# A change to a kernel

A Trainium2 kernel in Tile for eight cores. Each change is traced through the code before it is run; then its result is given, and at the end why.

## The inputs

From the reference program:

~~~python
D_MODEL = 2048
BATCH = 1
SEQ = 256
DEPTH = 1
SSD_HEADS = 32
SSD_HEAD_DIM = 64
SSD_WIDTH = SSD_HEADS * SSD_HEAD_DIM
SSD_GROUPS = 8
SSD_STATE = 128
SSD_CONV = 4
SSD_CHUNK = 128
SSD_XBC = SSD_WIDTH + 2 * SSD_GROUPS * SSD_STATE
SSD_NORM_EPS = 1e-5
S5_GROUP_CH = 16
S5_GROUPS = 64
S5_WIDTH = S5_GROUPS * S5_GROUP_CH
S5_STATE = 64
RWKV_HEADS = 16
RWKV_HEAD_DIM = 64
RWKV_WIDTH = RWKV_HEADS * RWKV_HEAD_DIM
RWKV_LORA = 64
RWKV_LNX_EPS = 64e-5
N_BRANCHES = 3
COL_SIZES = (SSD_WIDTH, SSD_XBC, SSD_HEADS, S5_WIDTH, S5_WIDTH, 4 * RWKV_WIDTH, RWKV_LORA, RWKV_LORA, N_BRANCHES * D_MODEL)
IN_COLS = sum(COL_SIZES)
DEEPNORM_ALPHA = (2 * DEPTH) ** 0.25
DEEPNORM_BETA = (8 * DEPTH) ** -0.25
LN_EPS = 1e-5
kernel_name = 'hybrid_ssd_s5_rwkv7_gated_deepnorm'
~~~

The reference program's inputs, by name, type and shape, before any split over the cores:

~~~text
x: bfloat16 [1, 256, 2048]
w_in: bfloat16 [1, 2048, 18592]
ssd_conv_w: bfloat16 [1, 4, 4096]
ssd_conv_b: bfloat16 [1, 4096]
ssd_dt_bias: bfloat16 [1, 32]
ssd_a_log: bfloat16 [1, 32]
ssd_d: bfloat16 [1, 32]
ssd_norm_w: bfloat16 [1, 2048]
s5_lambda_re: bfloat16 [1, 64, 64]
s5_lambda_im: bfloat16 [1, 64, 64]
s5_log_dt: bfloat16 [1, 64]
s5_b_re: bfloat16 [1, 64, 64, 16]
s5_b_im: bfloat16 [1, 64, 64, 16]
s5_c_re: bfloat16 [1, 64, 16, 64]
s5_c_im: bfloat16 [1, 64, 16, 64]
s5_d: bfloat16 [1, 1024]
s5_w_glu: bfloat16 [1, 1024, 1024]
s5_b_glu: bfloat16 [1, 1024]
rwkv_mu: bfloat16 [1, 4, 1024]
rwkv_mu_lora: bfloat16 [1, 2, 64]
rwkv_w0: bfloat16 [1, 1024]
rwkv_w2: bfloat16 [1, 64, 1024]
rwkv_a0: bfloat16 [1, 1024]
rwkv_a2: bfloat16 [1, 64, 1024]
rwkv_k_k: bfloat16 [1, 1024]
rwkv_k_a: bfloat16 [1, 1024]
rwkv_r_k: bfloat16 [1, 16, 64]
rwkv_lnx_w: bfloat16 [1, 1024]
rwkv_lnx_b: bfloat16 [1, 1024]
gate_b: bfloat16 [1, 3, 2048]
w_branch_a: bfloat16 [1, 2048, 2048]
w_branch_b: bfloat16 [1, 1024, 2048]
w_branch_c: bfloat16 [1, 1024, 2048]
w_out: bfloat16 [1, 2048, 2048]
ln_g: bfloat16 [1, 2048]
ln_b: bfloat16 [1, 2048]
~~~

## The kernel

This version passes the check below. Parts that the changes do not touch are left out, as marked.

~~~python
import numpy as np
import ml_dtypes
from concourse import mybir
import concourse.bass as bass
BF = mybir.dt.bfloat16
F32 = mybir.dt.float32
ACT = mybir.ActivationFunctionType
ALU = mybir.AluOpType
ADD, MUL, SUB, MAX, MIN, POW = ALU.add, ALU.mult, ALU.subtract, ALU.max, ALU.min, ALU.pow
OFF_Z, OFF_X, OFF_B, OFF_C, OFF_DT = 0, 2048, 4096, 5120, 6144
OFF_U, OFF_ZB, OFF_R, OFF_LORA, OFF_G = 6176, 7200, 8224, 12320, 12448
ALPHA = 2.0 ** 0.25
NW4 = 14
ALL = ("core_a", "core_b", "hbm")
def input_shard_spec():
    return {
        "ssd_dt_bias": (None, ALL), "ssd_a_log": (None, ALL), "ssd_d": (None, ALL),
        "ssd_norm_w": (None, ALL),
        "s5_lambda_re": (None, ALL, None), "s5_lambda_im": (None, ALL, None), "s5_log_dt": (None, ALL),
        "s5_b_re": (None, ALL, None, None), "s5_b_im": (None, ALL, None, None),
        "s5_c_re": (None, ALL, None, None), "s5_c_im": (None, ALL, None, None),
        "s5_d": (None, ALL), "s5_w_glu": (None, None, ALL), "s5_b_glu": (None, ALL),
        "rwkv_mu": (None, None, ALL), "rwkv_w0": (None, ALL), "rwkv_w2": (None, None, ALL),
        "rwkv_a0": (None, ALL), "rwkv_a2": (None, None, ALL), "rwkv_k_k": (None, ALL),
        "rwkv_k_a": (None, ALL), "rwkv_r_k": (None, ALL, None),
        "rwkv_lnx_w": (None, ALL), "rwkv_lnx_b": (None, ALL),
        "gate_b": (None, None, ALL),
        "w_branch_a": (None, None, ALL), "w_branch_b": (None, None, ALL), "w_branch_c": (None, None, ALL),
        "w_out": (None, None, ALL), "ln_g": (None, ALL), "ln_b": (None, ALL),
    }
def _masks():
    i = np.arange(128)[:, None]
    j = np.arange(128)[None, :]
    b64 = (i // 64) == (j // 64)
    b8 = (i // 8) == (j // 8)
    m = {}
    m["ident"] = i == j
    m["m8T"] = b8 & (i < j)
    m["m8"] = b8 & (j < i)
    m["mpp"] = b64 & ~b8 & (j < i)
    m["sT"] = b64 & (i < j)
    m["iT"] = b64 & (i <= j)
    m["tri"] = i <= j
    m["ones"] = np.ones((128, 128))
    m["strict"] = i > j
    m["b64"] = b64
    m["iota"] = np.broadcast_to(np.arange(256), (128, 256))
    g8 = np.arange(8)[None, None, :]
    m["bsel"] = (g8 == 2 * np.arange(4)[None, :, None] + (np.arange(128) // 64)[:, None, None]).reshape(128, 32)
    m["hsel"] = np.stack([np.arange(128) < 64, np.arange(128) >= 64], axis=1)
    names = list(m)
    at = dict(zip(names, np.cumsum([0] + [m[n].shape[1] for n in names])))
    at["end"] = sum(m[n].shape[1] for n in names)
    return at, {n: m[n].shape[1] for n in names}, np.concatenate([m[n].astype(np.float32) for n in names], axis=1).astype(ml_dtypes.bfloat16)
def kernel(tc, ins, outs):
    nc = tc.nc
    V, S, G, T, SP = nc.vector, nc.scalar, nc.gpsimd, nc.tensor, nc.sync
    pid = nc.sync.partition_id()
    pid_a = nc.gpsimd.partition_id()
    m_at, m_w, mk = _masks()
    masks_d = nc.inline_tensor(mk, name="mask_table")
    import contextlib
    with contextlib.ExitStack() as es:
        P1 = es.enter_context(tc.tile_pool(name="p1", bufs=1))
        WP = es.enter_context(tc.tile_pool(name="wp", bufs=1))
        PS = es.enter_context(tc.psum_pool(name="ps", bufs=1))
        TAGS = {}
        for tag, bufs, nms in (
                ("f1", 12, "kinv_y kinv_n yrs_y yrs_n grs_y grs_n x2_0_a x2_1_a B2_a C2_a e_n e_ex kkn kp bv du ys zc xm_f kx_f rx_f vx_f zc_f zbs_th zs2_0_th zs2_1_th x2_0_t x2_1_t B2_t C2_t tw lw cx kf kk0 kinv b2 y2 yrs yn tg grs yf yc0 zct"),
                ("hop", 20, "N8 N8T F FT Q0 S2 S2T Gm GT S4T T8T E ET Qa E2 E2T Qb E4T Qc"),
                ("t2", 7, "dar ysd vr vi ra ra2 sr si mf mf2 hf xal cbk bbk"),
                ("irb", 2, "ir0b ir1b ir2b"),
                ("t4", 2, "rt_a rt_k bu DA")):
            for n in nms.split():
                TAGS[n] = (tag, bufs)
                if tag == "hop":
                    TAGS[n + "_0"] = TAGS[n + "_1"] = (tag, bufs)
        def tl(shape, dt=BF, name="t"):
            if name in TAGS:
                tag, bufs = TAGS[name]
                return P1.tile(shape, dt, name=name, tag=tag, bufs=bufs)
            return P1.tile(shape, dt, name=name)
        def w4(shape, name):
            return WP.tile(shape, BF, name=name, tag="w4", bufs=NW4)
        PSB = {"ms": 2, "pj": 3, "rw": 3}
        def psum(kind, shape, dt=F32, bufs=None):
            kind = {"big": "ms", "rh": "rw"}.get(kind, kind)
            return PS.tile(shape, dt, name=kind, tag=kind, bufs=PSB[kind])
        big = []
        def load(out, in_, window=3):
            ins_ = SP.dma_start(out=out, in_=in_)
            if len(big) >= window:
                tc.add_manual_dep(ins_.ins, big[-window].ins.name,
                                  mybir.DependencyInfo(mybir.DependencyClass.Sync, mybir.DependencyReason.DATA),
                                  reason="load window")
            big.append(ins_)
            return ins_
        rst = tl([128, 256], F32, name="rst")
        G.memset(rst[:], 1.0)
        for c in range(4):
            G.memset(rst[:, 64 * c:64 * c + 1], 0.0)
        mt = tl([128, m_at["end"]], name="masks")
        S.dma_start(out=mt[:], in_=masks_d[:, :])
        M = {n: mt[:, m_at[n]:m_at[n] + m_w[n]] for n in m_w}
        ident = M["ident"]
        xs_ = []
        for a in range(2):
            t = w4([128, 2048], "x_sb%d" % a)
            load(out=t[:], in_=ins["x"][0][a * 128:(a + 1) * 128, :])
            xs_.append(t)
        st = tl([64, 128], name="stage")
        V.memset(st[:], 0.0)
        cw, cb_ = ins["ssd_conv_w"][0], ins["ssd_conv_b"]
        def row(eng, r0, n, src):
            eng.dma_start(out=st[r0:r0 + n, :], in_=src)
        row(S, 28, 1, ins["rwkv_mu_lora"][0].rearrange("a b -> (a b)").unsqueeze(0))
        row(S, 24, 4, ins["rwkv_mu"][0])
        for r, nme in ((29, "rwkv_w0"), (30, "rwkv_a0"), (31, "rwkv_k_k")):
            row(S, r, 1, ins[nme][:, :])
        st5 = tl([16, 128], name="stage_s5")
        V.memset(st5[:], 0.0)
        ldt2 = tl([4, 2], name="ldt2")
        dd2 = tl([2, 2], name="dd2")
        bre = tl([128, 4, 16], name="bre")
        bim = tl([128, 4, 16], name="bim")
        cre = tl([128, 64], name="cre")
        cim = tl([128, 64], name="cim")
        dtba = tl([128, 2, 4], name="dtba")
        stl = tl([64, 128], name="stage_late")
        V.memset(stl[:], 0.0)
        wl2 = tl([128, 128], name="wl2")
        def rowl(r0, n, src):
            G.dma_start(out=stl[r0:r0 + n, :], in_=src)
        G.dma_start(out=ldt2[:], in_=ins["s5_log_dt"][0].rearrange("(i g) -> i g", g=2))
        G.dma_start(out=dtba[:, 0, :], in_=ins["ssd_dt_bias"][0].partition_broadcast(128))
        G.dma_start(out=dtba[:, 1, :], in_=ins["ssd_a_log"][0].partition_broadcast(128))
        G.dma_start(out=st5[0:4, :], in_=ins["s5_lambda_re"][0].rearrange("(i g) p -> i (g p)", g=2))
        G.dma_start(out=st5[4:8, :], in_=ins["s5_lambda_im"][0].rearrange("(i g) p -> i (g p)", g=2))
        G.dma_start(out=st5[8:9, :], in_=ins["s5_d"][:, :])
        G.dma_start(out=bre[:], in_=ins["s5_b_re"][0].rearrange("(i g) p h -> (g p) i h", g=2))
        G.dma_start(out=bim[:], in_=ins["s5_b_im"][0].rearrange("(i g) p h -> (g p) i h", g=2))
        G.dma_start(out=cre[:], in_=ins["s5_c_re"][0].rearrange("g h p -> (g h) p"))
        G.dma_start(out=cim[:], in_=ins["s5_c_im"][0].rearrange("g h p -> (g h) p"))
        row(G, 32, 1, ins["rwkv_k_a"][:, :])
        row(G, 33, 1, ins["rwkv_r_k"][0].rearrange("a b -> (a b)").unsqueeze(0))
        G.dma_start(out=wl2[0:64, :], in_=ins["rwkv_w2"][0])
        G.dma_start(out=wl2[64:128, :], in_=ins["rwkv_a2"][0])
        for t in range(2):
            rowl(4 * t, 4, cw[:, bass.ds(pid_a * 256 + t * 128, 128)])
        rowl(8, 4, cw[:, bass.ds(pid_a * 128 + 2048, 128)])
        rowl(12, 4, cw[:, bass.ds(pid_a * 128 + 3072, 128)])
        rowl(16, 2, cb_[0][bass.ds(pid_a * 256, 256)].rearrange("(t c) -> t c", c=128))
        rowl(18, 1, cb_[:, bass.ds(pid_a * 128 + 2048, 128)])
        rowl(19, 1, cb_[:, bass.ds(pid_a * 128 + 3072, 128)])
        G.dma_start(out=dd2[:], in_=ins["ssd_d"][0].rearrange("(i g) -> i g", g=2))
        rowl(20, 2, ins["ssd_norm_w"][0].rearrange("(t c) -> t c", c=128))
        rowl(36, 6, ins["gate_b"][0].rearrange("b (t c) -> (b t) c", c=128))
        for r, nme in ((23, "s5_b_glu"), (34, "rwkv_lnx_w"), (35, "rwkv_lnx_b")):
            rowl(r, 1, ins[nme][:, :])
        lngb = tl([128, 2, 256], name="lngb")
        G.dma_start(out=lngb[:, 0, :], in_=ins["ln_g"][0].partition_broadcast(128))
        G.dma_start(out=lngb[:, 1, :], in_=ins["ln_b"][0].partition_broadcast(128))
        w = ins["w_in"][0]
        def wload(name, off, cols, mult, dyn=True):
            o = pid * mult + off if dyn else off
            n = 2048 // cols if cols >= 128 else 16
            ts = []
            for s in range(16 // min(n, 16)):
                t = w4([128, n, cols], name + str(s)) if cols >= 128 else tl([128, n, cols], name=name)
                load(out=t[:],
                             in_=w[s * n * 128:(s + 1) * n * 128, bass.ds(o, cols)].rearrange("(j p) c -> p j c", p=128))
                ts.append(t)
            return lambda j, c0=0, c1=cols: ts[j // n][:, j % n, c0:c1]
        w_dt = wload("w_dt", OFF_DT, 4, 4)
        w_lora = wload("w_lora", OFF_LORA, 128, 0, dyn=False)
        w_k = wload("w_k", OFF_R + 1024, 128, 128)
        w_v = wload("w_v", OFF_R + 2048, 128, 128)
# ... lines 178 to 187 left out
        w_g = [wload("w_g%d" % b, OFF_G + b * 2048, 256, 256) for b in range(3)]
        def wrows(src, nj, name):
            src = src.rearrange("(j p) c -> p j c", p=128)
            ts = []
            for s in range(nj // 8):
                t = w4([128, 8, 256], name + str(s))
                load(out=t[:], in_=src[:, s * 8:(s + 1) * 8, :])
                ts.append(t)
            return lambda j, c0=0, c1=256: ts[j // 8][:, j % 8, c0:c1]
        wbr = {nme: wrows(ins["w_branch_" + nme][0], nj, "wb" + nme) for nme, nj in (("a", 16), ("b", 8), ("c", 8))}
        wo = wrows(ins["w_out"][0], 16, "wo")
# ... lines 199 to 203 left out
        yc_all = tl([128, 8, 256], name="yc_all")
        mg_all = tl([128, 8, 512], name="mg_all")
        st_all = tl([128, 8, 8], name="st_all")
        o_all = tl([128, 8, 512], name="o_all")
        shared = [yg_all, ya_all, yb_all, yc_all, mg_all, st_all, o_all]
        cc = es.enter_context(tc.collective(replica_groups=[list(range(8))],
                                            shared_outs=[t[:] for t in shared], sems=7))
        sems = list(cc.sems)
        def bcast(k, mine):
            inc = cc.remote_dma_broadcast_einops(shared[k][:], mine, remote_sem=sems[k], repeat="R p f -> S p R f")
            cc.wait_inc(sems[k], inc, acquire=[shared[k][:]])
        LATE = (set(range(24)) - {22}) | {34, 35} | set(range(36, 42))
        prm = tl([128, 64], F32, name="prm")
        prml = tl([128, 64], F32, name="prml")
        der = tl([128, 32], F32, name="der")
        derl = tl([128, 32], F32, name="derl")
        prm5 = tl([128, 16], F32, name="prm5")
        pldt = tl([128, 4], F32, name="pldt")
        S5R = {22: 8, 42: 0, 46: 4}
        def col(r, n=1):
            if r in S5R:
                return prm5[:, S5R[r]:S5R[r] + n]
            return (prml if r in LATE else prm)[:, r:r + n]
        dcol = lambda r, n=1: (derl if r >= 9 else der)[:, r:r + n]
        def early_params():
            pst = psum("rw", [128, 64], BF)
            T.transpose(pst[:], st[:], ident[0:64, 0:64])
            V.tensor_copy(prm[:], pst[:])
            V.tensor_scalar(dcol(0, 5), col(24, 5), -1.0, 1.0, MUL, ADD)
            V.tensor_scalar(dcol(5, 2), col(29, 2), 0.5, None, MUL)
            V.tensor_scalar(dcol(7), col(32), 0.5, None, MUL)
            V.tensor_scalar(dcol(8), col(32), -0.5, 1.0, MUL, ADD)
        def late_params():
            ps_ = psum("ms", [128, 64], BF, bufs=2)
            T.transpose(ps_[:], stl[:], ident[0:64, 0:64])
            V.tensor_copy(prml[:], ps_[:])
            V.tensor_scalar(dcol(9), col(23), 0.5, None, MUL)
            V.tensor_scalar(dcol(10, 6), col(36, 6), 0.5, None, MUL)
            V.tensor_scalar(dcol(18, 2), col(20, 2), 0.5, None, MUL)
            d2b = tl([2, 2, 64], name="d2b")
            V.tensor_copy(d2b[:], dd2[:].unsqueeze(2).to_broadcast([2, 2, 64]))
            pst2 = psum("big", [128, 2], BF)
            T.transpose(pst2[:], d2b[:].rearrange("p a b -> p (a b)"), ident[0:2, 0:2])
            V.tensor_scalar(derl[:, 16:18], pst2[:], 0.5, None, MUL)
        def s5_params():
            ps_ = psum("big", [128, 16], BF)
            T.transpose(ps_[:], st5[:], ident[0:16, 0:16])
            V.tensor_copy(prm5[:], ps_[:])
            l2b = tl([4, 2, 64], name="l2b")
            V.tensor_copy(l2b[:], ldt2[:].unsqueeze(2).to_broadcast([4, 2, 64]))
            ps2 = psum("big", [128, 4], BF)
            T.transpose(ps2[:], l2b[:].rearrange("p a b -> p (a b)"), ident[0:4, 0:4])
            V.tensor_copy(pldt[:], ps2[:])
        es.enter_context(tc.manual_schedule(engines={mybir.EngineType.PE}))
        xT = tl([128, 16, 256], name="xT")
        for g4 in range(4):
            px = psum("big", [128, 4, 256], BF)
            for j in range(4):
                for a in range(2):
                    T.transpose(px[:, j, a * 128:(a + 1) * 128],
                                xs_[a][:, (g4 * 4 + j) * 128:(g4 * 4 + j + 1) * 128], ident)
            if g4 % 2:
                S.copy(xT[:, g4 * 4:g4 * 4 + 4, :], px[:])
            else:
                V.tensor_copy(xT[:, g4 * 4:g4 * 4 + 4, :], px[:])
        early_params()
        def proj(wt, ct=0):
            p = psum("pj", [128, 256])
            for j in range(16):
                T.matmul(p[:], wt(j, ct * 128, ct * 128 + 128), xT[:, j, :], start=(j == 0), stop=(j == 15))
            return p
        def act(out, in_, f=ACT.Identity, **kw):
            return S.activation(out, in_, f, **kw)
        I32 = mybir.dt.int32
        def rsqrt(x, name):
            y = tl(list(x.shape), F32, name=name + "_y")
            t = tl(list(x.shape), F32, name=name + "_n")
            V.tensor_scalar(y[:].bitcast(I32), x.bitcast(I32), 1, None, ALU.logical_shift_right)
            V.tensor_scalar(y[:].bitcast(I32), y[:].bitcast(I32), -1, 0x5f3759df, MUL, ADD)
            for k in range(2):
                V.tensor_tensor(t[:], y[:], y[:], MUL)
                V.scalar_tensor_tensor(t[:], t[:], -0.5, x, MUL, MUL)
                V.scalar_tensor_tensor(x if k else y[:], t[:], 1.5, y[:], ADD, MUL)
        def inv_root(sqs, sel, mul, add, out_kind, lo=None):
            n = sel.shape[-1]
            ps_ = psum(out_kind, [128, 2, n])
            for a in range(2):
                for k, sq in enumerate(sqs):
                    T.matmul(ps_[:, a, :], sq[:, a * 128:(a + 1) * 128], sel, start=(k == 0), stop=(k == len(sqs) - 1))
            rnm = "ir%d" % len(inv_names)
            inv_names.append(rnm)
            x = tl([128, 2, n], F32, name=rnm)
            if lo:
                V.tensor_scalar(x[:], ps_[:], mul, None, MAX)
            else:
                V.tensor_scalar(x[:], ps_[:], mul, add, MUL, ADD)
            rsqrt(x[:], rnm)
            xb = tl([128, 2, 128], F32, name=rnm + "b")
            V.tensor_copy(xb[:].rearrange("p a (n w) -> p a n w", n=n), x[:].unsqueeze(3).to_broadcast([128, 2, n, 128 // n]))
            po = psum(out_kind, [128, 256])
            for a in range(2):
                T.matmul(po[:, a * 128:(a + 1) * 128], xb[:, a, :], identf[:], start=True, stop=True)
            return po
        inv_names = []
        identf = tl([128, 128], F32, name="identf")
        V.tensor_copy(identf[:], ident)
        def shifted(wt, r, name, dt=BF):
            p = proj(wt)
            t = tl([128, 256], F32, name=name + "_f")
            act(t[:], p[:], ACT.Copy, scale=dcol(r - 24))
            o = tl([128, 256], dt, name=name)
            V.scalar_tensor_tensor(o[:, 1:256], p[:, 0:255], col(r), t[:, 1:256], MUL, ADD)
            V.tensor_copy(o[:, 0:1], t[:, 0:1])
            return o
        def silu2(p, name):
            th = tl([128, 256], F32, name=name + "_th")
            act(th[:], p, ACT.Tanh, scale=0.5)
            o = tl([128, 256], F32, name=name)
            V.scalar_tensor_tensor(o[:], th[:], 1.0, p, ADD, MUL)
            return o
        def two(name):
            return [tl([128, 2, 128], name="%s_%d" % (name, h)) for h in range(2)]
        def bc(m, n):
            return m.unsqueeze(1).to_broadcast([128, n, 128])
        def pairp(h, lt, rtile):
            p = psum("rh", [128, 2, 128])
            hs = slice(64 * h, 64 * h + 64)
            for pr in range(2):
                ts = slice(128 * pr, 128 * pr + 128)
                T.matmul(p[:, pr, :], lt[hs, ts], rtile[hs, ts], start=True, stop=True)
            return p
        def tokmaj(src):
            p = psum("rh", [128, 2, 128], BF)
            for pr in range(2):
                T.transpose(p[:, pr, :], src[:, 128 * pr:128 * pr + 128], ident)
            return p
        def hop(terms, name, eng):
            o = two(name)
            pp = psum("rh", [128, 2, 2, 128])
            for h in range(2):
                p = pp[:, h]
                for pr in range(2):
                    for k, (l, r_) in enumerate(terms):
                        T.matmul(p[:, pr, :], ident if l is None else l[h][:, pr, :], r_[h][:, pr, :],
                                 start=(k == 0), stop=(k == len(terms) - 1))
                if eng is S:
                    S.copy(o[h][:], p)
                else:
                    V.tensor_copy(o[h][:], p)
            return o
        def conv(p, tile, name):
            acc = tl([128, 256], F32, name=name + "_a")
            act(acc[:], p[:], scale=col(4 * tile + 3), bias=col(16 + tile))
            for k in (2, 1, 0):
                d = 3 - k
                V.scalar_tensor_tensor(acc[:, d:256], p[:, 0:256 - d], col(4 * tile + k), acc[:, d:256], MUL, ADD)
            th = tl([128, 256], F32, name=name + "_t")
            act(th[:], acc[:], ACT.Tanh, scale=0.5)
            o = tl([128, 256], name=name)
            V.scalar_tensor_tensor(o[:], th[:], 1.0, acc[:], ADD, MUL)
            return o
        pdt = psum("ms", [128, 2, 4], bufs=2)
        for a in range(2):
            for j in range(16):
# ... lines 368 to 371 left out
        V.scalar_tensor_tensor(dtn[:], dth[:], -1.0, dth[:], MUL, MIN)
        act(dtn[:], dtn[:], ACT.Exp)
        act(dtn[:], dtn[:], ACT.Ln, bias=1.0)
        dts = tl([128, 2, 4], F32, name="dts")
        V.scalar_tensor_tensor(dts[:], dth[:], 0.0, dtn[:], MAX, ADD)
        alog = tl([128, 4], F32, name="alog")
        act(alog[:], dtba[:, 1, :], ACT.Exp)
        da = tl([128, 2, 4], F32, name="da")
        V.scalar_tensor_tensor(da[:], dts[:], -1.0, alog[:].unsqueeze(1).to_broadcast([128, 2, 4]), MUL, MUL)
        dahl = tl([128, 2, 2, 4], name="dahl")
        V.tensor_copy(dahl[:, 0], da[:])
        V.tensor_tensor(dahl[:, 1], da[:], dahl[:, 0], SUB)
        DA = tl([128, 2, 2, 4, 128], name="DA")
        for hl in range(2):
            for t in range(2):
                V.tensor_tensor(DA[:, hl, t], bc(M["strict"], 4),
                                dahl[:, hl, t, :].unsqueeze(2).to_broadcast([128, 4, 128]), MUL)
        dar = tl([128, 2, 4, 128], name="dar")
        for hl in range(2):
            V.tensor_copy(dar[:, hl], dahl[:, hl, 1, :].unsqueeze(2).to_broadcast([128, 4, 128]))
        xm = shifted(w_lora, 28, "xm")
        act(xm[0:64, :], xm[0:64, :], ACT.Tanh)
        pw = psum("rw", [128, 256])
        T.matmul(pw[:], wl2[0:64, :], xm[0:64, :], start=True, stop=True)
        tw = tl([128, 256], F32, name="tw")
        act(tw[:], pw[:], ACT.Tanh, scale=0.5, bias=dcol(5))
        pa = psum("rw", [128, 256])
        T.matmul(pa[:], wl2[64:128, :], xm[64:128, :], start=True, stop=True)
        ta_ = tl([128, 256], F32, name="ta_")
        act(ta_[:], pa[:], ACT.Tanh, scale=0.5, bias=dcol(6))
        C1 = -0.5 * float(np.exp(-0.5))
        lw = tl([128, 256], F32, name="lw")
        V.tensor_scalar(lw[:], tw[:], C1, C1, MUL, ADD)
        cs = tl([128, 256], F32, name="cs")
        V.tensor_tensor_scan(cs[:], rst[:], lw[:], 0.0, MUL, ADD)
        ei = tl([128, 4, 65], F32, name="ei")
        V.memset(ei[:, :, 0:1], 1.0)
        e_n = tl([128, 256], F32, name="e_n")
        ch = lambda t: t.rearrange("p (c l) -> p c l", c=4)
        act(ei[:, :, 1:65], ch(cs[:]), ACT.Exp)
        act(e_n[:], cs[:], ACT.Exp, scale=-1.0)
        e_in, e_ex = ei[:, :, 1:65], ei[:, :, 0:64]
        kf = tl([128, 256], F32, name="kf")
        act(kf[:], ta_[:], scale=dcol(7), bias=dcol(8))
        s5_params()
        lre, lim, ldt = col(42, 4), col(46, 4), pldt[:]
        s5 = tl([128, 24, 4], F32, name="s5p")
        q = lambda k: s5[:, k, :]
        (DT, XX, TH, MAG, MM1, ANG, KK, RR, SN, CS, CM1, SI, LRM1, LI, DEN, QR, QI, T1, T2) = range(19)
        phi = q(19)
        S.activation(q(DT), ldt, ACT.Exp)
        V.tensor_tensor(q(XX), lre, q(DT), MUL)
        V.tensor_tensor(q(ANG), lim, q(DT), MUL)
        V.tensor_scalar(q(KK), q(ANG), float(1 / (2 * np.pi)), 12582912.0, MUL, ADD)
        V.tensor_scalar(q(KK), q(KK), 12582912.0, None, SUB)
        V.scalar_tensor_tensor(q(RR), q(KK), -6.28125, q(ANG), MUL, ADD)
        V.scalar_tensor_tensor(q(RR), q(KK), -float(2 * np.pi - 6.28125), q(RR), MUL, ADD)
        V.tensor_scalar(phi, q(RR), 0.5, None, MUL)
        V.tensor_scalar(phi, phi, -1.5707963, 1.5707963, MAX, MIN)
        S.activation(q(SN), phi, ACT.Sin)
        V.tensor_scalar(phi, phi, 1.5707963, 3.1415925, ADD, MIN)
        S.activation(q(CS), phi, ACT.Sin)
        V.scalar_tensor_tensor(q(CM1), q(SN), -2.0, q(SN), MUL, MUL)
        V.scalar_tensor_tensor(q(SI), q(SN), 2.0, q(CS), MUL, MUL)
        turn = tl([128, 4], F32, name="turn")
        V.tensor_scalar(turn[:], q(RR), float(1 / (2 * np.pi)), None, MUL)
        rt_a = tl([128, 4, 256], F32, name="rt_a")
        rt_k = tl([128, 4, 256], F32, name="rt_k")
        V.tensor_tensor(rt_a[:], M["iota"].unsqueeze(1).to_broadcast([128, 4, 256]),
                        turn[:].unsqueeze(2).to_broadcast([128, 4, 256]), MUL)
        V.tensor_scalar(rt_k[:], rt_a[:], 12582912.0, None, ADD)
        V.scalar_tensor_tensor(rt_a[:], rt_k[:], 12582912.0, rt_a[:], SUB, SUB)
        rcb = tl([128, 4, 256], name="rcb")
        rsb = tl([128, 4, 256], name="rsb")
        S.activation(rsb[:], rt_a[:], ACT.Sin, scale=-6.283185)
        S.activation(rt_k[:], rt_a[:], ACT.Sin, scale=3.1415925)
        S.activation(rt_k[:], rt_k[:], ACT.Square)
        V.tensor_scalar(rcb[:], rt_k[:], -2.0, 1.0, MUL, ADD)
        S.activation(q(TH), q(XX), ACT.Tanh, scale=0.5)
        V.tensor_scalar(q(T1), q(TH), -1.0, 1.0, MUL, ADD)
        V.reciprocal(q(T1), q(T1))
        V.scalar_tensor_tensor(q(MAG), q(TH), 1.0, q(T1), ADD, MUL)
        V.scalar_tensor_tensor(q(MM1), q(TH), 2.0, q(T1), MUL, MUL)
        V.tensor_tensor(q(T1), q(MAG), q(CM1), MUL)
        V.tensor_tensor(q(LRM1), q(T1), q(MM1), ADD)
        V.tensor_tensor(q(LI), q(MAG), q(SI), MUL)
        V.tensor_tensor(q(T1), lre, lre, MUL)
        V.tensor_tensor(q(T2), lim, lim, MUL)
        V.tensor_tensor(q(DEN), q(T1), q(T2), ADD)
        V.reciprocal(q(DEN), q(DEN))
        V.tensor_tensor(q(T1), q(LRM1), lre, MUL)
        V.tensor_tensor(q(T2), q(LI), lim, MUL)
        V.tensor_tensor(q(T1), q(T1), q(T2), ADD)
        V.tensor_tensor(q(QR), q(T1), q(DEN), MUL)
        V.tensor_tensor(q(T1), q(LI), lre, MUL)
        V.tensor_tensor(q(T2), q(LRM1), lim, MUL)
        V.tensor_tensor(q(T1), q(T1), q(T2), SUB)
        V.tensor_tensor(q(QI), q(T1), q(DEN), MUL)
        tri2 = mt[:, m_at["tri"]:m_at["tri"] + 256]
        Lm = tl([128, 4, 384], name="Lm")
        for h in range(4):
            p = psum("ms", [128, 384], bufs=2)
            for cols, t, rhs, rest in ((slice(0, 128), 0, M["tri"], False), (slice(128, 256), 0, M["ones"], True),
                                       (slice(256, 384), 1, M["tri"], False)):
                terms = [(DA[:, hl, t, h, :], rhs) for hl in range(2)]
                if rest:
                    terms += [(dar[:, hl, h, :], M["tri"]) for hl in range(2)]
                for k, (l, r_) in enumerate(terms):
                    T.matmul(p[:, cols], l, r_, start=(k == 0), stop=(k == len(terms) - 1))
            act(Lm[:, h, :], p[:], ACT.Exp)
        kx = shifted(w_k, 25, "kx")
        kk0 = tl([128, 256], F32, name="kk0")
        V.tensor_scalar(kk0[:], kx[:], col(31), None, MUL)
        ksq = tl([128, 256], name="ksq")
        act(ksq[:], kk0[:], ACT.Square)
        kinv = inv_root([ksq], M["hsel"], 1e-24, None, "rw", lo=True)
        kkn = tl([128, 256], F32, name="kkn")
        V.tensor_tensor(kkn[:], kk0[:], kinv[:], MUL)
        at = tl([128, 256], name="at")
        V.scalar_tensor_tensor(ch(at[:]), ch(kkn[:]), -1.0, e_ex, MUL, MUL)
        b2 = tl([128, 256], F32, name="b2")
        V.scalar_tensor_tensor(b2[:], ta_[:], 1.0, kkn[:], ADD, MUL)
        bt = tl([128, 256], name="bt")
        V.scalar_tensor_tensor(bt[:], b2[:], 0.5, e_n[:], MUL, MUL)
        kp = tl([128, 256], F32, name="kp")
        V.tensor_tensor(kp[:], kx[:], kf[:], MUL)
        kt = tl([128, 256], name="kt")
        V.tensor_tensor(kt[:], kp[:], e_n[:], MUL)
        bb = tl([128, 2, 4, 16], F32, name="bb")
        t1, t2 = tl([128, 4, 16], F32, name="bt1"), tl([128, 4, 16], F32, name="bt2")
        qr = q(QR).unsqueeze(2).to_broadcast([128, 4, 16])
        qi = q(QI).unsqueeze(2).to_broadcast([128, 4, 16])
        V.tensor_tensor(t1[:], bre[:], qr, MUL)
        V.tensor_tensor(t2[:], bim[:], qi, MUL)
        V.tensor_tensor(bb[:, 0], t1[:], t2[:], SUB)
        V.tensor_tensor(t1[:], bim[:], qr, MUL)
        V.tensor_tensor(t2[:], bre[:], qi, MUL)
        V.tensor_tensor(bb[:, 1], t1[:], t2[:], ADD)
        bbk = tl([128, 2, 4, 8, 16], name="bbk")
        cbk = tl([128, 2, 8, 64], name="cbk")
        bsel = M["bsel"].rearrange("p (i g) -> p i g", i=4)
        for ri in range(2):
            V.tensor_tensor(bbk[:, ri], bb[:, ri].unsqueeze(2).to_broadcast([128, 4, 8, 16]),
                            bsel.unsqueeze(3).to_broadcast([128, 4, 8, 16]), MUL)
        gsel = tl([128, 2, 8], F32, name="gsel")
        V.tensor_reduce(gsel[:, 0], ident.rearrange("p (g h) -> p g h", h=16), mybir.AxisListType.X, ADD)
        V.tensor_scalar(gsel[:, 1], gsel[:, 0], -1.0, None, MUL)
        for ri, src in ((0, cre), (1, cim)):
            V.tensor_tensor(cbk[:, ri], src[:].unsqueeze(1).to_broadcast([128, 8, 64]),
                            gsel[:, ri].unsqueeze(2).to_broadcast([128, 8, 64]), MUL)
        BT = tl([128, 2, 4, 128], name="BT")
        CT = tl([128, 2, 4, 128], name="CT")
        for ri in range(2):
            pb = psum("ms", [128, 4, 128], BF, bufs=2)
            for i in range(4):
                T.transpose(pb[:, i, :], bbk[:, ri, i].rearrange("p a b -> p (a b)"), ident)
            S.copy(BT[:, ri], pb[:])
            pc = psum("ms", [128, 4, 128], BF, bufs=2)
            for i in range(4):
                T.transpose(pc[:, i, :], cbk[:, ri, 2 * i:2 * i + 2].rearrange("p a b -> p (a b)"), ident)
            S.copy(CT[:, ri], pc[:])
        N8, N8T, Npp, AkT, RbT, RkT, Q0, F, FT = (two(n) for n in ("N8", "N8T", "Npp", "AkT", "RbT", "RkT", "Q0", "F", "FT"))
        for h in range(2):
# ... lines 535 to 538 left out
            V.tensor_tensor(Npp[h][:], p[:], bc(M["mpp"], 2), MUL)
            V.tensor_tensor(F[h][:], N8[h][:], bc(ident, 2), ADD)
            V.tensor_tensor(FT[h][:], N8T[h][:], bc(ident, 2), ADD)
        vx = shifted(w_v, 26, "vx")
        Vt = tl([128, 2, 128], name="Vt")
        Bt = tl([128, 2, 128], name="Bt")
# ... lines 545 to 561 left out
        for ri in range(2):
            for i2 in range(2):
                p = psum("ms", [128, 2, 256], bufs=2)
                for ii in range(2):
                    T.matmul(p[:, ii, :], BT[:, ri, i2 * 2 + ii, :], ub[:], start=True, stop=True)
                S.copy(bu[:, ri, i2 * 2:i2 * 2 + 2, :], p[:])
        vr = tl([128, 4, 256], name="vr")
# ... lines 569 to 578 left out
        GT = hop([(S2, FT), (None, FT)], "GT", V)
        S4T = hop([(S2, S2T)], "S4T", V)
        for h in range(2):
            p = psum("rh", [128, 2, 64])
            for pr in range(2):
                T.matmul(p[:, pr, :], AkT[h][:, pr, :], Vt[:, pr, 64 * h:64 * h + 64], start=True, stop=True)
            S.copy(Q0[h][:, :, 64:128], p[:])
        sr = tl([128, 4, 256], name="sr")
# ... lines 587 to 591 left out
        T8T = hop([(Gm, S4T), (None, GT)], "T8T", V)
        rx = shifted(w_r, 24, "rx")
        rt = tl([128, 256], name="rt")
        V.tensor_tensor(ch(rt[:]), ch(rx[:]), e_in, MUL)
        rk = tl([128, 256], name="rk")
        V.scalar_tensor_tensor(rk[:], rx[:], col(33), kp[:], MUL, MUL)
# ... lines 598 to 603 left out
        E = hop([(T8T, Npp)], "E", S)
        ET = hop([(Npp, T8T)], "ET", V)
# ... lines 606 to 622 left out
        x2.append(conv(proj(w_x, 1), 1, "x2_1"))
        p = psum("ms", [128, 256], bufs=2)
        for i in range(4):
            T.matmul(p[:], CT[:, 0, i, :], xr[:, i, :], start=(i == 0), stop=False)
        for i in range(4):
            T.matmul(p[:], CT[:, 1, i, :], xi[:, i, :], start=False, stop=(i == 3))
        ys = tl([128, 256], F32, name="ys")
        V.tensor_tensor(ys[:], p[:], du[:], ADD)
        y2 = tl([128, 256], F32, name="y2")
        act(y2[:], ys[:], ACT.Square)
        V.tensor_scalar(y2[:], y2[:], 0.044715, 1.0, MUL, ADD)
        V.tensor_tensor(y2[:], y2[:], ys[:], MUL)
        act(y2[:], y2[:], ACT.Tanh, scale=0.7978845608028654)
        yg2 = tl([128, 256], name="yg2")
        V.scalar_tensor_tensor(yg2[:], y2[:], 1.0, ys[:], ADD, MUL)
# ... lines 638 to 643 left out
        for h in range(2):
            p = psum("rh", [128, 2, 128])
            for pr in range(2):
                T.matmul(p[:, pr, :], E4T[h][:, pr, :], Qc[h][:, pr, :], start=True, stop=False)
                T.matmul(p[:, pr, :], ident, Qc[h][:, pr, :], start=False, stop=True)
            V.tensor_copy(Wd[:, :, h, :], p[:, :, 0:64])
            S.copy(Ud[:, :, h, :], p[:, :, 64:128])
        fl = lambda t, rows, pr: t[rows, pr].rearrange("p a b -> p (a b)")
        MZ = []
        for c2 in range(2):
            rows = slice(64 * c2, 64 * c2 + 64)
            n = 2 - c2
            p = psum("rw", [128, 2, 2, 128])
            for pr in range(n):
                T.matmul(p[:, pr, 0, :], fl(Wd, rows, pr), Bt[rows, pr, :], start=True, stop=True)
                T.matmul(p[:, pr, 1, :], Bt[rows, pr, :], fl(Ud, rows, pr), start=True, stop=False)
                T.matmul(p[:, pr, 1, :], Kt[rows, pr, :], Vt[rows, pr, :], start=False, stop=True)
            o = tl([128, 2, 2, 128], name="MZ%d" % c2)
            V.tensor_tensor(o[:, 0:n].rearrange("p a b c -> p (a b) c"), p[:, 0:n].rearrange("p a b c -> p (a b) c"),
# ... lines 663 to 665 left out
        Rbar = tl([128, 2, 128], name="Rbar")
        p = psum("rw", [128, 2, 128])
        for h in range(2):
            for pr in range(2):
                T.matmul(p[64 * h:64 * h + 64, pr, :], Wd[:, pr, h, :], RbT[h][:, pr, :], start=True, stop=True)
        V.tensor_tensor(Rbar[:], p[:], rt[:].rearrange("p (a b) -> p a b", a=2), ADD)
        Sc = [None]
# ... lines 673 to 689 left out
        V.scalar_tensor_tensor(cbm[:, 256:384], p[:, 256:384], 0.25, M["tri"], MUL, MUL)
# ... lines 691 to 806 left out
        AX = mybir.AxisListType.X
# ... lines 808 to 835 left out
~~~

## The check

Each version is built for the chip and then run in the instruction-level simulator with its race detector on. The run must end, and the outputs must be finite and agree with the reference within bounds. A version can fail by a data race, a semaphore race, a deadlock, NaN or inf, wrong values, a read of memory that it has not written, or a refusal by the build. The simulator fills memory that was never written with NaN and refuses most reads of bytes that still belong to an earlier tile. Tile gives a tile its slot at its first write; tiles of one tag take their slots in the order in which the code first writes them, while other ready work may be reordered; a deadlock over slots is found when the kernel is built. The race detector takes semaphore waits and drains, with what follows from them, as order. Queue order serves between TensorE's matmuls and transposes, except in the row-tile case below; on another engine it does not order a compute instruction's write after an earlier compute instruction's read, whatever the distance. It also counts as data races, when nothing orders them, two engines on one PSUM bank and 32-partition quadrant, reads included; two matmuls from different row tiles of one tiling mode into one bank and quadrant; and two Pool instructions in which different Q7 cores both read or both write the same 16 partitions, the cores being counted from each operand's start partition. A wait on an engine's compute instruction covers its earlier compute instructions. Most reads of SBUF or PSUM bytes last written under another tensor's name are refused, padding included.

## Change 1, to the kernel above

~~~diff
--- before.py
+++ after.py
@@ -100,11 +100,12 @@
         for c in range(4):
             G.memset(rst[:, 64 * c:64 * c + 1], 0.0)
         mt = tl([128, m_at["end"]], name="masks")
-        S.dma_start(out=mt[:], in_=masks_d[:, :])
         M = {n: mt[:, m_at[n]:m_at[n] + m_w[n]] for n in m_w}
         ident = M["ident"]
         xs_ = []
         for a in range(2):
+            if a:
+                SP.dma_start(out=mt[:], in_=masks_d[:, :])
             t = w4([128, 2048], "x_sb%d" % a)
             load(out=t[:], in_=ins["x"][0][a * 128:(a + 1) * 128, :])
             xs_.append(t)
@@ -114,9 +115,10 @@
         def row(eng, r0, n, src):
             eng.dma_start(out=st[r0:r0 + n, :], in_=src)
         row(S, 28, 1, ins["rwkv_mu_lora"][0].rearrange("a b -> (a b)").unsqueeze(0))
-        row(S, 24, 4, ins["rwkv_mu"][0])
         for r, nme in ((29, "rwkv_w0"), (30, "rwkv_a0"), (31, "rwkv_k_k")):
             row(S, r, 1, ins[nme][:, :])
+        row(S, 24, 4, ins["rwkv_mu"][0])
+        stm = tl([2, 128], name="stage_mid")
         st5 = tl([16, 128], name="stage_s5")
         V.memset(st5[:], 0.0)
         ldt2 = tl([4, 2], name="ldt2")
@@ -131,20 +133,20 @@
         wl2 = tl([128, 128], name="wl2")
         def rowl(r0, n, src):
             G.dma_start(out=stl[r0:r0 + n, :], in_=src)
-        G.dma_start(out=ldt2[:], in_=ins["s5_log_dt"][0].rearrange("(i g) -> i g", g=2))
         G.dma_start(out=dtba[:, 0, :], in_=ins["ssd_dt_bias"][0].partition_broadcast(128))
         G.dma_start(out=dtba[:, 1, :], in_=ins["ssd_a_log"][0].partition_broadcast(128))
+        G.dma_start(out=ldt2[:], in_=ins["s5_log_dt"][0].rearrange("(i g) -> i g", g=2))
         G.dma_start(out=st5[0:4, :], in_=ins["s5_lambda_re"][0].rearrange("(i g) p -> i (g p)", g=2))
         G.dma_start(out=st5[4:8, :], in_=ins["s5_lambda_im"][0].rearrange("(i g) p -> i (g p)", g=2))
-        G.dma_start(out=st5[8:9, :], in_=ins["s5_d"][:, :])
+        row(G, 32, 1, ins["rwkv_k_a"][:, :])
+        G.dma_start(out=wl2[0:64, :], in_=ins["rwkv_w2"][0])
+        G.dma_start(out=wl2[64:128, :], in_=ins["rwkv_a2"][0])
         G.dma_start(out=bre[:], in_=ins["s5_b_re"][0].rearrange("(i g) p h -> (g p) i h", g=2))
         G.dma_start(out=bim[:], in_=ins["s5_b_im"][0].rearrange("(i g) p h -> (g p) i h", g=2))
         G.dma_start(out=cre[:], in_=ins["s5_c_re"][0].rearrange("g h p -> (g h) p"))
         G.dma_start(out=cim[:], in_=ins["s5_c_im"][0].rearrange("g h p -> (g h) p"))
-        row(G, 32, 1, ins["rwkv_k_a"][:, :])
-        row(G, 33, 1, ins["rwkv_r_k"][0].rearrange("a b -> (a b)").unsqueeze(0))
-        G.dma_start(out=wl2[0:64, :], in_=ins["rwkv_w2"][0])
-        G.dma_start(out=wl2[64:128, :], in_=ins["rwkv_a2"][0])
+        G.dma_start(out=stm[0:1, :], in_=ins["s5_d"][:, :])
+        G.dma_start(out=stm[1:2, :], in_=ins["rwkv_r_k"][0].rearrange("a b -> (a b)").unsqueeze(0))
         for t in range(2):
             rowl(4 * t, 4, cw[:, bass.ds(pid_a * 256 + t * 128, 128)])
         rowl(8, 4, cw[:, bass.ds(pid_a * 128 + 2048, 128)])
@@ -219,10 +221,14 @@
         derl = tl([128, 32], F32, name="derl")
         prm5 = tl([128, 16], F32, name="prm5")
         pldt = tl([128, 4], F32, name="pldt")
-        S5R = {22: 8, 42: 0, 46: 4}
+        S5R = {42: 0, 46: 4}
+        MID = {22: 0, 33: 1}
+        prmm = tl([128, 2], F32, name="prmm")
         def col(r, n=1):
             if r in S5R:
                 return prm5[:, S5R[r]:S5R[r] + n]
+            if r in MID:
+                return prmm[:, MID[r]:MID[r] + n]
             return (prml if r in LATE else prm)[:, r:r + n]
         dcol = lambda r, n=1: (derl if r >= 9 else der)[:, r:r + n]
         def early_params():
@@ -245,6 +251,10 @@
             pst2 = psum("big", [128, 2], BF)
             T.transpose(pst2[:], d2b[:].rearrange("p a b -> p (a b)"), ident[0:2, 0:2])
             V.tensor_scalar(derl[:, 16:18], pst2[:], 0.5, None, MUL)
+        def mid_params():
+            ps_ = psum("big", [128, 2], BF)
+            T.transpose(ps_[:], stm[:], ident[0:2, 0:2])
+            V.tensor_copy(prmm[:], ps_[:])
         def s5_params():
             ps_ = psum("big", [128, 16], BF)
             T.transpose(ps_[:], st5[:], ident[0:16, 0:16])
@@ -254,7 +264,7 @@
             ps2 = psum("big", [128, 4], BF)
             T.transpose(ps2[:], l2b[:].rearrange("p a b -> p (a b)"), ident[0:4, 0:4])
             V.tensor_copy(pldt[:], ps2[:])
-        es.enter_context(tc.manual_schedule(engines={mybir.EngineType.PE}))
+        es.enter_context(tc.manual_schedule(engines={mybir.EngineType.PE, mybir.EngineType.Activation}))
         xT = tl([128, 16, 256], name="xT")
         for g4 in range(4):
             px = psum("big", [128, 4, 256], BF)
@@ -389,30 +399,18 @@
         dar = tl([128, 2, 4, 128], name="dar")
         for hl in range(2):
             V.tensor_copy(dar[:, hl], dahl[:, hl, 1, :].unsqueeze(2).to_broadcast([128, 4, 128]))
-        xm = shifted(w_lora, 28, "xm")
-        act(xm[0:64, :], xm[0:64, :], ACT.Tanh)
-        pw = psum("rw", [128, 256])
-        T.matmul(pw[:], wl2[0:64, :], xm[0:64, :], start=True, stop=True)
-        tw = tl([128, 256], F32, name="tw")
-        act(tw[:], pw[:], ACT.Tanh, scale=0.5, bias=dcol(5))
-        pa = psum("rw", [128, 256])
-        T.matmul(pa[:], wl2[64:128, :], xm[64:128, :], start=True, stop=True)
-        ta_ = tl([128, 256], F32, name="ta_")
-        act(ta_[:], pa[:], ACT.Tanh, scale=0.5, bias=dcol(6))
-        C1 = -0.5 * float(np.exp(-0.5))
-        lw = tl([128, 256], F32, name="lw")
-        V.tensor_scalar(lw[:], tw[:], C1, C1, MUL, ADD)
-        cs = tl([128, 256], F32, name="cs")
-        V.tensor_tensor_scan(cs[:], rst[:], lw[:], 0.0, MUL, ADD)
-        ei = tl([128, 4, 65], F32, name="ei")
-        V.memset(ei[:, :, 0:1], 1.0)
-        e_n = tl([128, 256], F32, name="e_n")
-        ch = lambda t: t.rearrange("p (c l) -> p c l", c=4)
-        act(ei[:, :, 1:65], ch(cs[:]), ACT.Exp)
-        act(e_n[:], cs[:], ACT.Exp, scale=-1.0)
-        e_in, e_ex = ei[:, :, 1:65], ei[:, :, 0:64]
-        kf = tl([128, 256], F32, name="kf")
-        act(kf[:], ta_[:], scale=dcol(7), bias=dcol(8))
+        tri2 = mt[:, m_at["tri"]:m_at["tri"] + 256]
+        Lm = tl([128, 4, 384], name="Lm")
+        for h in range(4):
+            p = psum("ms", [128, 384], bufs=2)
+            for cols, t, rhs, rest in ((slice(0, 128), 0, M["tri"], False), (slice(128, 256), 0, M["ones"], True),
+                                       (slice(256, 384), 1, M["tri"], False)):
+                terms = [(DA[:, hl, t, h, :], rhs) for hl in range(2)]
+                if rest:
+                    terms += [(dar[:, hl, h, :], M["tri"]) for hl in range(2)]
+                for k, (l, r_) in enumerate(terms):
+                    T.matmul(p[:, cols], l, r_, start=(k == 0), stop=(k == len(terms) - 1))
+            act(Lm[:, h, :], p[:], ACT.Exp)
         s5_params()
         lre, lim, ldt = col(42, 4), col(46, 4), pldt[:]
         s5 = tl([128, 24, 4], F32, name="s5p")
@@ -467,18 +465,30 @@
         V.tensor_tensor(q(T2), q(LRM1), lim, MUL)
         V.tensor_tensor(q(T1), q(T1), q(T2), SUB)
         V.tensor_tensor(q(QI), q(T1), q(DEN), MUL)
-        tri2 = mt[:, m_at["tri"]:m_at["tri"] + 256]
-        Lm = tl([128, 4, 384], name="Lm")
-        for h in range(4):
-            p = psum("ms", [128, 384], bufs=2)
-            for cols, t, rhs, rest in ((slice(0, 128), 0, M["tri"], False), (slice(128, 256), 0, M["ones"], True),
-                                       (slice(256, 384), 1, M["tri"], False)):
-                terms = [(DA[:, hl, t, h, :], rhs) for hl in range(2)]
-                if rest:
-                    terms += [(dar[:, hl, h, :], M["tri"]) for hl in range(2)]
-                for k, (l, r_) in enumerate(terms):
-                    T.matmul(p[:, cols], l, r_, start=(k == 0), stop=(k == len(terms) - 1))
-            act(Lm[:, h, :], p[:], ACT.Exp)
+        xm = shifted(w_lora, 28, "xm")
+        act(xm[0:64, :], xm[0:64, :], ACT.Tanh)
+        pw = psum("rw", [128, 256])
+        T.matmul(pw[:], wl2[0:64, :], xm[0:64, :], start=True, stop=True)
+        tw = tl([128, 256], F32, name="tw")
+        act(tw[:], pw[:], ACT.Tanh, scale=0.5, bias=dcol(5))
+        pa = psum("rw", [128, 256])
+        T.matmul(pa[:], wl2[64:128, :], xm[64:128, :], start=True, stop=True)
+        ta_ = tl([128, 256], F32, name="ta_")
+        act(ta_[:], pa[:], ACT.Tanh, scale=0.5, bias=dcol(6))
+        C1 = -0.5 * float(np.exp(-0.5))
+        lw = tl([128, 256], F32, name="lw")
+        V.tensor_scalar(lw[:], tw[:], C1, C1, MUL, ADD)
+        cs = tl([128, 256], F32, name="cs")
+        V.tensor_tensor_scan(cs[:], rst[:], lw[:], 0.0, MUL, ADD)
+        ei = tl([128, 4, 65], F32, name="ei")
+        V.memset(ei[:, :, 0:1], 1.0)
+        e_n = tl([128, 256], F32, name="e_n")
+        ch = lambda t: t.rearrange("p (c l) -> p c l", c=4)
+        act(ei[:, :, 1:65], ch(cs[:]), ACT.Exp)
+        act(e_n[:], cs[:], ACT.Exp, scale=-1.0)
+        e_in, e_ex = ei[:, :, 1:65], ei[:, :, 0:64]
+        kf = tl([128, 256], F32, name="kf")
+        act(kf[:], ta_[:], scale=dcol(7), bias=dcol(8))
         kx = shifted(w_k, 25, "kx")
         kk0 = tl([128, 256], F32, name="kk0")
         V.tensor_scalar(kk0[:], kx[:], col(31), None, MUL)
@@ -497,6 +507,7 @@
         V.tensor_tensor(kp[:], kx[:], kf[:], MUL)
         kt = tl([128, 256], name="kt")
         V.tensor_tensor(kt[:], kp[:], e_n[:], MUL)
+        mid_params()
         bb = tl([128, 2, 4, 16], F32, name="bb")
         t1, t2 = tl([128, 4, 16], F32, name="bt1"), tl([128, 4, 16], F32, name="bt2")
         qr = q(QR).unsqueeze(2).to_broadcast([128, 4, 16])
~~~

### Trace

1. Hunks in order.
 - The `mt` load moves from the S queue to SP, inside the `xs_` loop at `a == 1`.
 - `row(S, 24, 4, ...)` moves behind the three single rows; a new tile `stm` [2,128] bf16 appears.
 - The G loads are reordered. `s5_d` goes to `stm[0:1]` instead of `st5[8:9]`, and `rwkv_r_k` to `stm[1:2]` instead of `st[33]`.
 - `S5R` loses key 22; `MID = {22: 0, 33: 1}` and `prmm` [128,2] F32 are new, and `col` gets a branch.
 - `mid_params()` is new and takes one "big" PSUM tile, tag ms.
 - `manual_schedule` now covers Activation as well as PE.
 - The Lm block moves ahead of `s5_params()`; the lora block (`xm` to `kf`) moves behind `q(QI)`.
 - `mid_params()` is called after `kt`.

2. Masks. `M = {n: mt[:, ...]}` is now built before the tile's first write. These are only access patterns; the first write in code is `SP.dma_start(out=mt[:], in_=masks_d[:, :])` at a=1, and no reader comes between. The first readers are the `T.transpose(..., ident)` calls in the xT loop, later in code, so Tile records a dependency on the DMA. The load writes all columns up to `m_at["end"]`. The DMA is not appended to `big`, so the window arithmetic is unchanged: at x_sb1 `len(big)` is 1, below 3. SP may issue a plain DMA from DRAM to SBUF. Closed.

3. Is every byte of `stm` written before the transpose, given that it has no memset? Row 0 comes from `ins["s5_d"][:, :]`, the same [1,128] source that filled `st5[8:9]`. Row 1 comes from `rwkv_r_k` flattened, 2 heads by 64 = 128 elements. The transpose reads `stm[:]`, exactly those two rows. Both DMAs are earlier in code, and Tile makes the transpose wait for them.

4. What of the rows left behind? `st` row 33 and `st5` row 8 are no longer loaded, but `V.memset(st[:], 0.0)` and `V.memset(st5[:], 0.0)` cover them, so the full transposes read zeros rather than unwritten bytes. Columns `prm[:,33]` and `prm5[:,8]` then hold zeros. Is either still read? `col(33)` now takes the MID branch, `prmm[:, 1:2]`, and `col(22)` takes `prmm[:, 0:1]`. `S5R` still sends 42 to 0 and 46 to 4, matching rows 0-3 and 4-7 of `st5`. The `der` operations read `col(24,5)`, `col(29,2)` and `col(32)`; row 32 still goes to `st`. `derl` reads 23, 36.. and 20.., all in LATE. No printed line reads the stale columns.

5. Are `prmm` readers traced after its writer? `V.tensor_copy(prmm[:], ps_[:])` sits after `kt`. `col(33)` is printed in `rk`, well after. The use of `col(22)` is in a left-out part; `du`, which it should feed, is not printed, though the first printed use of `du` is in `ys`, far later. The code around `ub` in lines 545-561 lies after `mid_params()`. None of the printed lines before the call uses 22 or 33.

6. Legality of the new transpose. The input is [2,128] bf16, the identity `ident[0:2, 0:2]`, the output [128,2] bf16 in PSUM. The Trainium skill says a PE transpose of 2-byte elements writes two slots as one 4-byte word, and an odd count or a step would disturb neighbours. Here the count is 2 with unit step from a bank start, so one aligned word per partition. The copy out is VectorE from PSUM to F32 in SBUF, which is legal. `prmm` as a pointer scalar is F32 [128,1]. Growth in SBUF is one row of 256 bytes plus a small padded tile; the total cannot be formed from the printed lines.

7. The heavy question: with ACT fixed to code order beside PE, can a slot wait close a cycle? An ACT or PE instruction would have to wait, itself or through the data it needs, for a slot whose last reader is later in code. Take each tag in turn.
 t4 (2 slots: `rt_a rt_k bu DA`). First-write order is DA, rt_a, rt_k, bu. In the old order, DA's readers (the Lm matmuls, and through PSUM tag ms the `act(Lm...)` behind them) came after `S.activation(rsb[:], rt_a[:], ...)` and `S.activation(rt_k[:], ...)`. rt_k needed DA's slot, so with ACT in order the Sin on rt_k would have stood before the Exp on Lm. In the new order all four `h` trips of Lm precede rt_a. Trip h=0 and h=1 take both ms tiles, h=2 waits for Exp of h=0, h=3 for Exp of h=1; ACT issues those Exps next, with nothing in front that depends on them. DA is then free, rt_a and rt_k take the two slots, and `bu` waits for rt_a (last read by the rt_k Sin) or rt_k (last read by `rcb`), both earlier. No cycle.

8. Tag f1 (12 slots). Neither the s5 block nor Lm has an f1 name, so relative order is unchanged: xm_f, tw, lw, e_n, kf, kx_f, kk0, kkn, b2, kp, then vx_f. That is ten by `kp`, eleven with vx_f. By `kt` the readers of xm_f, tw, lw, e_n, kf, kx_f, kk0, kkn and b2 have all been traced. Later `vx`'s ACT write finds slots whose readers are earlier.
 Tag t2 (7 slots): dar, bbk, cbk in some order; dar is read in Lm, now earlier; bbk and cbk by the BT and CT transposes before `vr`. Safe.
 Tag hop (20 slots, ten pairs): N8, N8T, F, FT, S2, S2T, Gm, GT, S4T, Q0 make ten; T8T is the eleventh pair, and N8 and N8T should be read out in making the squares; those lines are left out, and their relative order is untouched.

9. PSUM tags under both fixed engines. ms: pdt, then four Lm tiles, then two of `s5_params`, then `mid_params`, then BT and CT tiles. Each is evacuated by V or by the S instruction that follows it in code, so a later PE write waits only on an earlier reader. rw: pst of early_params, pw, pa, the two of `inv_root`; `po` is read by `kkn` before further use. pj: the w_lora tile is read by the ACT Copy and by V within `shifted`. All consistent.

10. Moved lora block. Does anything between its old and new place read its names? The s5 block uses `lre`, `lim`, `ldt`, `q`, `phi`; Lm uses DA and dar. Neither reads `ta_`, `e_n`, `kf` or `ch`. First readers of those, `at`, `b2`, `bt` and `kp`, stay later. The Lm loop rebinds `t`, `p`, `h`; the s5 block uses none of them. `w_lora` is still consumed before `w_k`, so their w4 slots free in load order, and Lm needs no w4 tile.

11. ACT DMAs. The `row(S, ...)` calls precede `enter_context`, write distinct rows of `st`, and wait for no data but the V memset, so the fixed ACT stream cannot block on itself through them. The left-out parts (691-806, 808-835) also come under ACT order; whether a slot tag there is overcommitted in code order cannot be read here.

12. Weighing: no printed line yields an unwritten read, an illegal operand or a cycle. The riskiest piece is Activation in `manual_schedule`; it is closed for t4 by the Lm block standing before `rt_a`. The riskiest new access is `prmm`, closed by `mid_params()` before `bb`. The remaining risk is a slot deadlock in left-out ACT code. The forecast is a pass.

Verdict before the run: it passes the check (chance of passing: 82 in 100).

### Result

The version passed the check.

## Why change 1 passed

A near version deadlocked:

~~~text
concourse.bass_interp.DeadlockException: Deadlock detected!
Tile ms_469 (needed by I-470, InstMatmult from kernel.py::490) is waiting for a slot of tag 'ms' (without tag= or offset=, a tile's tag is its name) of pool 'ps' (bufs=2); all of that tag's slots are held by ms_449, ms_459.
Tile rt_k_418 (needed by I-420, InstTensorScalarPtr from kernel.py::452) is waiting for a slot of tag 't4' of pool 'p1' (bufs=2); all of that tag's slots are held by DA_342, rt_a_417.
[cut]
~~~

From that version to this one:

~~~diff
--- before.py
+++ after.py
@@ -400,28 +400,16 @@
         for hl in range(2):
             V.tensor_copy(dar[:, hl], dahl[:, hl, 1, :].unsqueeze(2).to_broadcast([128, 4, 128]))
-        xm = shifted(w_lora, 28, "xm")
-        act(xm[0:64, :], xm[0:64, :], ACT.Tanh)
-        pw = psum("rw", [128, 256])
-        T.matmul(pw[:], wl2[0:64, :], xm[0:64, :], start=True, stop=True)
-        tw = tl([128, 256], F32, name="tw")
-        act(tw[:], pw[:], ACT.Tanh, scale=0.5, bias=dcol(5))
-        pa = psum("rw", [128, 256])
-        T.matmul(pa[:], wl2[64:128, :], xm[64:128, :], start=True, stop=True)
-        ta_ = tl([128, 256], F32, name="ta_")
-        act(ta_[:], pa[:], ACT.Tanh, scale=0.5, bias=dcol(6))
-        C1 = -0.5 * float(np.exp(-0.5))
-        lw = tl([128, 256], F32, name="lw")
-        V.tensor_scalar(lw[:], tw[:], C1, C1, MUL, ADD)
-        cs = tl([128, 256], F32, name="cs")
-        V.tensor_tensor_scan(cs[:], rst[:], lw[:], 0.0, MUL, ADD)
-        ei = tl([128, 4, 65], F32, name="ei")
-        V.memset(ei[:, :, 0:1], 1.0)
-        e_n = tl([128, 256], F32, name="e_n")
-        ch = lambda t: t.rearrange("p (c l) -> p c l", c=4)
-        act(ei[:, :, 1:65], ch(cs[:]), ACT.Exp)
-        act(e_n[:], cs[:], ACT.Exp, scale=-1.0)
-        e_in, e_ex = ei[:, :, 1:65], ei[:, :, 0:64]
-        kf = tl([128, 256], F32, name="kf")
-        act(kf[:], ta_[:], scale=dcol(7), bias=dcol(8))
+        tri2 = mt[:, m_at["tri"]:m_at["tri"] + 256]
+        Lm = tl([128, 4, 384], name="Lm")
+        for h in range(4):
+            p = psum("ms", [128, 384], bufs=2)
+            for cols, t, rhs, rest in ((slice(0, 128), 0, M["tri"], False), (slice(128, 256), 0, M["ones"], True),
+                                       (slice(256, 384), 1, M["tri"], False)):
+                terms = [(DA[:, hl, t, h, :], rhs) for hl in range(2)]
+                if rest:
+                    terms += [(dar[:, hl, h, :], M["tri"]) for hl in range(2)]
+                for k, (l, r_) in enumerate(terms):
+                    T.matmul(p[:, cols], l, r_, start=(k == 0), stop=(k == len(terms) - 1))
+            act(Lm[:, h, :], p[:], ACT.Exp)
         s5_params()
         lre, lim, ldt = col(42, 4), col(46, 4), pldt[:]
@@ -478,16 +466,28 @@
         V.tensor_tensor(q(T1), q(T1), q(T2), SUB)
         V.tensor_tensor(q(QI), q(T1), q(DEN), MUL)
-        tri2 = mt[:, m_at["tri"]:m_at["tri"] + 256]
-        Lm = tl([128, 4, 384], name="Lm")
-        for h in range(4):
-            p = psum("ms", [128, 384], bufs=2)
-            for cols, t, rhs, rest in ((slice(0, 128), 0, M["tri"], False), (slice(128, 256), 0, M["ones"], True),
-                                       (slice(256, 384), 1, M["tri"], False)):
-                terms = [(DA[:, hl, t, h, :], rhs) for hl in range(2)]
-                if rest:
-                    terms += [(dar[:, hl, h, :], M["tri"]) for hl in range(2)]
-                for k, (l, r_) in enumerate(terms):
-                    T.matmul(p[:, cols], l, r_, start=(k == 0), stop=(k == len(terms) - 1))
-            act(Lm[:, h, :], p[:], ACT.Exp)
+        xm = shifted(w_lora, 28, "xm")
+        act(xm[0:64, :], xm[0:64, :], ACT.Tanh)
+        pw = psum("rw", [128, 256])
+        T.matmul(pw[:], wl2[0:64, :], xm[0:64, :], start=True, stop=True)
+        tw = tl([128, 256], F32, name="tw")
+        act(tw[:], pw[:], ACT.Tanh, scale=0.5, bias=dcol(5))
+        pa = psum("rw", [128, 256])
+        T.matmul(pa[:], wl2[64:128, :], xm[64:128, :], start=True, stop=True)
+        ta_ = tl([128, 256], F32, name="ta_")
+        act(ta_[:], pa[:], ACT.Tanh, scale=0.5, bias=dcol(6))
+        C1 = -0.5 * float(np.exp(-0.5))
+        lw = tl([128, 256], F32, name="lw")
+        V.tensor_scalar(lw[:], tw[:], C1, C1, MUL, ADD)
+        cs = tl([128, 256], F32, name="cs")
+        V.tensor_tensor_scan(cs[:], rst[:], lw[:], 0.0, MUL, ADD)
+        ei = tl([128, 4, 65], F32, name="ei")
+        V.memset(ei[:, :, 0:1], 1.0)
+        e_n = tl([128, 256], F32, name="e_n")
+        ch = lambda t: t.rearrange("p (c l) -> p c l", c=4)
+        act(ei[:, :, 1:65], ch(cs[:]), ACT.Exp)
+        act(e_n[:], cs[:], ACT.Exp, scale=-1.0)
+        e_in, e_ex = ei[:, :, 1:65], ei[:, :, 0:64]
+        kf = tl([128, 256], F32, name="kf")
+        act(kf[:], ta_[:], scale=dcol(7), bias=dcol(8))
         kx = shifted(w_k, 25, "kx")
         kk0 = tl([128, 256], F32, name="kk0")
~~~

The place most easily broken is tag `t4`, with two slots for `rt_a rt_k bu DA`, once Activation joins PE in `manual_schedule`. The printed code holds it by position: the loop ending in `act(Lm[:, h, :], p[:], ACT.Exp)` stands before `rt_a`, so `DA`'s last readers, the Lm matmuls, wait only for Exps that nothing blocked precedes.

The near version has that loop after the s5 block. Its message shows `rt_k_418` waiting while `DA_342` and `rt_a_417` hold both slots, and `ms_469` waiting while `ms_449` and `ms_459` hold tag `ms`. Counted from the hunk that starts at line 478 of that version, kernel.py line 490 is the `T.matmul` of the Lm loop. The numbers 449, 459 and 469 lie ten apart, which is one tile, eight matmuls and one Exp per trip, so `ms_469` is the third Lm tile and the holders are the first two. Their Exps stand on Activation behind `S.activation(rsb[:], rt_a[:], ACT.Sin, ...)` and the `rt_k` activations. `rsb` needs the `rt_a` rewritten from `rt_k`; `rt_k` needs `DA`'s slot; `DA` needs the remaining matmuls; those need an Exp. The cut message does not name the Activation link. In the starting kernel the same order was safe because only PE was fixed, so the Exps could go ahead of the Sins.

The rule, that a slot frees after its tile's last access and a fixed engine cannot pass a blocked instruction, comes from how Tile releases a tile and from `manual_schedule`; the message shows only the waits and the holders.

On a chip. No chip run of this version is shown, and a pass in the simulator leaves that open.

The trace in hindsight. Step 7 decided it and names the cycle the near version met. Step 8's count, ten by `kp` and eleven with `vx_f`, matches the printed lines: `inv_root` passes `ir0` to `rsqrt`, so its tiles are `ir0_y` and `ir0_n`, which are not in `TAGS` and take no f1 slot. Step 9's list for tag ms is incomplete: it begins at `pdt` and leaves out the four `px` tiles, since "big" maps to ms. Its conclusion stands, because each `px` is copied out in the xT loop, earlier in code. Step 8's hop release, step 5's use of `col(22)` and step 11 rested on left-out lines; the pass settles those doubts for the build and simulator only.

To carry over. When a further engine is put under `manual_schedule`, check for each small-`bufs` tag that the instructions releasing the old tile, PSUM evacuations on that engine included, stand in code before that engine's instructions that need the new tile.
